# A change to a kernel

A Trainium2 kernel in raw Bass. Each change is traced through the code before it is run; then its result is given, and at the end why.

## The inputs

From the reference program:

~~~python
D_MODEL = 1024
BATCH = 1
SEQ = 512
DEPTH = 2
DEC_BATCH = 8
DEC_SEQ = 8
PAST_LEN = 1024
PAGE_SIZE = 128
N_A = DEPTH // 2
N_B = DEPTH - N_A
DN_HEADS = 6
DN_DK = 128
DN_DV = 128
DN_CONV = 4
DN_CHUNK = 64
DN_QKV = DN_HEADS * (2 * DN_DK + DN_DV)
DN_WIDTH = DN_HEADS * DN_DV
SB_HEADS = 12
SB_DH = 64
SB_WIDTH = SB_HEADS * SB_DH
SB_BIAS_INIT = -9.0
Q_BLOCK = 128
N_MEM = 256
MEM_HEADS = 4
MEM_DH = 64
MEM_WIDTH = MEM_HEADS * MEM_DH
D_FF = 2816
FFN_CONV = 3
EPS = 1e-6
A_DN_COLS = DN_QKV + DN_WIDTH + 2 * DN_HEADS
A_IN_COLS = A_DN_COLS + MEM_WIDTH
A_MIX = DN_WIDTH + MEM_WIDTH
B_IN_COLS = SB_WIDTH + MEM_WIDTH
B_MIX = SB_WIDTH + MEM_WIDTH
kernel_name = "yoco_deltanet_stickbreaking_decoder_step"
~~~

The reference program's inputs, by name, type and shape:

~~~text
x_prompt: float32 [1, 512, 1024]
x_sample: float32 [8, 8, 1024]
mem_prompt: float32 [1, 256, 1024]
cache_k: float32 [80, 128, 12, 64]
cache_v: float32 [80, 128, 12, 64]
page_table: int32 [8, 8]
cache_mem_k: float32 [2, 8, 256, 4, 64]
cache_mem_v: float32 [2, 8, 256, 4, 64]
state_dn: float32 [1, 8, 6, 128, 128]
state_dn_conv: float32 [1, 8, 3, 2304]
state_ffn_conv: float32 [2, 8, 2, 5632]
norm_mix_pre: float32 [2, 1024]
norm_mix_post: float32 [2, 1024]
norm_ffn_pre: float32 [2, 1024]
norm_ffn_post: float32 [2, 1024]
w_in_a: float32 [1, 1024, 3340]
w_out_a: float32 [1, 1024, 1024]
dn_conv_w: float32 [1, 4, 2304]
dn_a_log: float32 [1, 6]
dn_dt_bias: float32 [1, 6]
dn_o_gain: float32 [1, 128]
kv_norm: float32 [1024]
w_kv: float32 [1024, 1536]
w_in_b: float32 [1, 1024, 1024]
w_out_b: float32 [1, 1024, 1024]
sb_bias: float32 [1, 12]
mem_norm: float32 [2, 1024]
w_mem_kv: float32 [2, 1024, 512]
ffn_w_up: float32 [2, 1024, 5632]
ffn_conv_w: float32 [2, 3, 5632]
ffn_conv_b: float32 [2, 5632]
ffn_w_down: float32 [2, 2816, 1024]
~~~

## The kernel

This version passes the check below. Parts that the changes do not touch are left out, as marked.

~~~python
from contextlib import ExitStack
import numpy as np
import concourse.bass as bass
from concourse import mybir
from concourse.alu_op_type import AluOpType as ALU
ACT = mybir.ActivationFunctionType
F32 = mybir.dt.float32
F32R = mybir.dt.float32r
I32 = mybir.dt.int32
AX_X = mybir.AxisListType.X
P = 128
D_MODEL = 1024
KD = D_MODEL // P
SEQ = 512
DEC_B, DEC_T = 8, 8
NS = DEC_B * DEC_T
NT = SEQ + NS
# ... lines 18 to 20 left out
DN_TAPS, FF_TAPS = 4, 3
FF = 2816 // P
SB_H, DH = 12, 64
SBC = SB_H * DH // P
MEMC = 2
N_MEM = 256
PAGES = 8
NC = PAGES + 1
QC = 2 * DEC_T
ZW = PAGES * P + NS
SLOT = KD * P
THIRDS = [KD, KD, FF - 2 * KD]
# ... lines 33 to 38 stand in the diff
CH = ARENA // NT
LEVELS = 7
LEVELS_S = 3
class Steps:
    def __init__(self, sem, names):
        self.sem, self.names, self.n, self.next = sem, names, len(names), 0
    def mark(self, name):
        assert self.names[self.next % self.n] == name, (name, self.names[self.next % self.n])
        self.next += 1
        return 1
    def at(self, name, turn=0):
        return (turn + 1) * self.n + self.names.index(name) + 1
    def skip(self, eng, turn, *names):
        for name in names:
            self.mark(name)
        before = self.at(names[0], turn) - 1
        if before:
            eng.wait_ge(self.sem, before)
        eng.sem_inc(self.sem, len(names))
# ... lines 58 to 89 left out
def build(nc, d):
    with ExitStack() as ctx:
        def sb(name, *shape, dt=F32):
            return ctx.enter_context(nc.sbuf_tensor(name, list(shape), dt))
        def sem(name):
            return ctx.enter_context(nc.semaphore(name))
        PB = ctx.enter_context(nc.psum_tensor("PB", [P, 8, 512], F32))
        hT = sb("hT", P, KD, NT)
        at = nc.sbuf_base
        arena = sb("arena", P, ARENA)
        BIG, MIX, XN = (QKV + DN_H), (QKV + DN_H) + KD, (QKV + DN_H) + 2 * KD
        big = arena[:, 0:BIG * NT]
        allv = arena[:, 0:CH * NT].rearrange("p (c n) -> p c n", n=NT)
        mixT, xnT = allv[:, BIG:MIX, :], allv[:, MIX:XN, :]
# ... lines 104 to 106 left out
        membuf = sb("membuf", P, 4 * SLOT)
        wparts = nc.alloc_sbuf_tensor_at("wparts", [P, 2, 2, SLOT], F32R, offset=mb_at)
        mkv = sb("mkv", P, 2, 2, 2, N_MEM)
        mq = sb("mq", P, MEMC, NT)
# ... lines 111 to 116 left out
        ffw = sb("ffw", P, 2, 2 * FF, FF_TAPS + 1)
# ... lines 118 to 136 left out
        for layer in range(2):
# ... lines 138 to 146 left out
        nalog, vmax, vsum, vrec = small[:, 14:20], small[:, 20:24], small[:, 24:28], small[:, 28:32]
# ... lines 148 to 152 left out
        acc = kvr[:, o:o + 2 * NT].rearrange("p (a n) -> p a n", a=2)
        o += 2 * NT
        gate = kvr[:, o:o + NT]
        kvT = kvr[:, 0:SBC * NT].rearrange("p (c n) -> p c n", c=SBC)
        o = SBC * NT
        vtok = kvr[:, o:o + NCH * SBC * P].rearrange("p (t n) -> p t n", t=NCH)
        o += NCH * SBC * P
# ... lines 160 to 164 left out
        sq_ready, sq_summed, rstd_ready, normed = sem("sq_ready"), sem("sq_summed"), sem("rstd_ready"), sem("normed")
        dve_own, act_own, pool_own = sem("dve_own"), sem("act_own"), sem("pool_own")
        conv_done, tail_kept, gated = sem("conv_done"), sem("tail_kept"), sem("gated")
        y_ready, pads_ready, pads_zeroed = sem("y_ready"), sem("pads_ready"), sem("pads_zeroed")
        stored = sem("stored")
        state_in = sem("state_in")
# ... lines 171 to 177 stand in the diff
            eng.dma_start(out, src).then_inc(stored, 16)
            n_stored[0] += 16
        class Own:
            def __init__(self, s):
                self.sem, self.value = s, 0
            def inc(self):
# ... lines 184 to 254 left out
        dn_s = steps("dns", dn_table(LEVELS_S, True))
# ... lines 256 to 270 left out
        def act_stats(act, name, src, n=NT, after=None):
            j = stat[name] - 1
            for k in range(KD):
                if j * KD + k >= 2:
                    act.wait_ge(sq_summed, j * KD + k - 1)
                if after:
                    act.wait_ge(hid, HID[after] - KD + k + 1)
# ... lines 278 to 287 left out
            nc.scalar.activation(rstd[:, 0:n], rstd[:, 0:n], ACT.Exp, scale=-0.5).then_inc(rstd_ready, 1)
        def dve_apply(dve, stat_name, name, src, dst, n=NT):
# ... lines 290 to 320 left out
        def act_xhi(act, name, ready):
            x, h, _ = PLACE[name]
            for c in range(dict(XSPLIT)[name]):
                ready(c)
                nc.scalar.activation(h[:, c, :], x[:, c, :], ACT.Copy).then_inc(xhi, 1)
# ... lines 326 to 364 left out
        def pe_plain(pe, name, x, n=NT, swap=False, count=2, first=0):
            u0 = UNIT0[name] + first
            def unit(i, k):
# ... lines 368 to 374 left out
                else:
                    for t in range(-(-n // P)):
                        m = min(P, n - t * P)
                        dst = PB[0:m, k, t * P:(t + 1) * P] if t < 4 else PB[0:m, 2 + k, 0:P]
# ... lines 379 to 389 left out
        def act_evac(act, name, place, count, first=0, scale=1.0, func=ACT.Copy, split=True, split_end=True):
            u0 = UNIT0[name] + first
            def turn(i, ahead):
                for k in range(2):
                    act.wait_ge(unit_done, 2 * i + (u0 + k + 1))
                    for dst, src in place(i, k):
                        last = nc.scalar.activation(dst, src, func, scale=scale)
                    last.then_inc(evacuated, 1)
                    if ahead:
                        act_hi(act, name, i, k, first + 2)
# ... lines 400 to 414 left out
        def act_down(act, name):
            u0 = UNIT0[name]
            def turn(i, end):
                for m in range(2):
                    for third in range(3):
                        w = 3 * m + third
                        act.wait_ge(unit_done, 6 * i + (u0 + w + 1))
                        if third == 2:
                            for b in range(2):
                                last = nc.scalar.activation(row(downv, 2 * i + m, b * HALF, (b + 1) * HALF),
                                                            PB[:, 2 * b + m, 0:HALF], ACT.Copy)
                            last.then_inc(evacuated, 3)
                        if not (end and w >= 4):
                            act_hi(act, name, 3 * i, w % 2, w // 2 * 2 + 2)
            with act.Fori(0, KD // 2 - 1) as i:
                turn(i, False)
            turn(KD // 2 - 1, True)
        conv_base = {"in_a": 0, "up0": QKV, "up1": QKV + 2 * FF}
        def scalar_of(a, c, j):
            return a[:, bass.ds(c, 1), j:j + 1].rearrange("p a b -> p (a b)")
        def act_conv(act, name, taps, units):
            pad, u0, cb = taps - 1, UNIT0[name], conv_base[name]
            with act.Fori(0, units // 2) as i:
                for k in range(2):
                    act.wait_ge(unit_done, 2 * i + (u0 + k + 1))
                    act.wait_ge(conv_done, 2 * i + (cb + k + 1))
                    act.wait_ge(tail_kept, 2 * i + (cb + k + 1))
                    nc.scalar.activation(rawp[:, k, pad:pad + HALF], PB[:, k, 0:HALF], ACT.Copy)
                    nc.scalar.activation(rawp[:, k, pad + HALF:pad + SEQ], PB[:, 2 + k, 0:SEQ - HALF], ACT.Copy)
                    nc.scalar.activation(raws[:, k, :, pad:pad + DEC_T],
# ... lines 445 to 460 stand in the diff
            base = dv.value
            with dve.Fori(0, units // 2) as i:
                own = 0
                for k in range(2):
                    dve.wait_ge(evacuated, 2 * i + (u0 + k + 1))
                    dve.wait_ge(pads_ready, 2 * i + (cb + k + 1))
                    dve.wait_ge(gated, 2 * i + (cb + k + 1))
                    dve.wait_ge(y_ready, i + (cb // 2 + 1))
                    for tap in range(taps):
                        w = scalar_of(wts, 2 * i + k, tap)
                        xp, xs = rawp[:, k, tap:tap + SEQ], raws[:, k, :, tap:tap + DEC_T]
                        ap_, as_ = acc[:, k, 0:SEQ], acc[:, k, SEQ:NT].rearrange("p (b t) -> p b t", b=DEC_B)
# ... lines 473 to 483 left out
                    last.then_inc(conv_done, 1)
                if name != "in_a":
                    dve.wait_ge(gated, 2 * i + (cb + 3))
                    dve.wait_ge(conv_done, 2 * i + (cb + 4))
                    nc.vector.scalar_tensor_tensor(out=row(bigv, i), in0=acc[:, 1, :],
                                                   scalar=scalar_of(ffw[:, int(name[-1]), :, :], 2 * i + 1, FF_TAPS),
                                                   in1=gate, op0=ALU.add, op1=ALU.mult).then_inc(y_ready, 1)
                else:
                    dve.sem_inc(y_ready, 1)
            dv.value = base + (units // 2) * (2 * (taps - 1))
        def pool_conv(pool, name, taps, units):
            pad, cb, u0 = taps - 1, conv_base[name], UNIT0[name]
            st = cstate[:, 0:units * DEC_B * pad].rearrange("p (c b n) -> p c b n", c=units, b=DEC_B)
            ne = cnew[:, 0:units * (DEC_B + 1) * pad].rearrange("p (c b n) -> p c b n", c=units, b=DEC_B + 1)
            with pool.Fori(0, units // 2) as i:
                for k in range(2):
                    pool.wait_ge(conv_done, 2 * i + (cb + k + 1))
                    pool.wait_ge(tail_kept, 2 * i + (cb + k + 1))
                    nc.gpsimd.tensor_copy(raws[:, k, :, 0:pad],
                                          st[:, bass.ds(2 * i + k, 1), :, :].rearrange("p a b n -> p (a b) n")).then_inc(pads_ready, 1)
# ... lines 504 to 517 left out
                    last = nc.tensor.matmul(baP[0:m, t, :], PLACE["in_a"][0][:, c, t * P:t * P + m], wba[:, c, :],
                                            start=c == 0, stop=c == KD - 1)
# ... lines 520 to 528 left out
        def act_tokens(act):
# ... lines 530 to 532 left out
            nc.scalar.activation(nalog, alog, ACT.Exp).then_inc(tk_act, 1)
# ... lines 534 to 597 left out
        def dn_pe(pe, s, c, before, levels, T, sample):
# ... lines 599 to 675 left out
            if not sample:
                for g in G:
                    wait("act", f"wt{g}")
                    for h in range(3 * g, 3 * g + 3):
                        dst = bank(2 + g)[:, h - 3 * g, :]
# ... lines 681 to 684 left out
                for g in G:
                    wait("act", f"vn{g}")
                    for h in range(3 * g, 3 * g + 3):
                        dst = bank(4 + g)[:, h - 3 * g, :]
# ... lines 689 to 697 left out
            else:
                wait("pool", "qd")
                wait("dve", "vb1")
                for h in range(DN_H):
# ... lines 702 to 706 left out
                    dst = PB[0:T, 2 + h % 2, 0:P]
# ... lines 708 to 712 left out
                    dst = bank(4 + h // 3, P, T)[:, h % 3, :]
# ... lines 714 to 728 left out
        def dn_act(act, s, c, before, levels, T, sample, cols):
# ... lines 730 to 776 left out
            for g in G:
                wait("pe", f"os{g}")
                nc.scalar.activation(heads(ro, g, P, T), bank(g, P, T), ACT.Ln, bias=epsc, scale=1.0 / P).then_inc(S_, mark(f"ol{g}"))
            for g in G:
                wait("act", f"ol{g}")
                nc.scalar.activation(heads(ro, g, P, T), heads(ro, g, P, T), ACT.Exp, scale=-0.5).then_inc(S_, mark(f"or{g}"))
        def dn_dve(dve, s, c, before, levels, T, sample, cols, out):
# ... lines 784 to 839 left out
            else:
                for h in range(DN_H):
# ... lines 842 to 844 left out
                    nc.vector.tensor_tensor(vmask, vnew[0:T, h, :].unsqueeze(1).to_broadcast([T, DEC_B, P]),
                                            same8[0:T, 0:T:DEC_T].unsqueeze(2).to_broadcast([T, DEC_B, P]),
                                            ALU.mult).then_inc(S_, mark(f"vm{h}"))
# ... lines 848 to 889 left out
        def dn_cols(c):
            def f(part, g):
                r = bigv[:, DN_H * part + 3 * g:DN_H * part + 3 * g + 3, :]
                return r[:, :, SEQ:NT] if isinstance(c, int) else r[:, :, bass.ds(c * P, P)]
            return f
        def dn_run(eng, e, fn, extra):
            eng.sem_inc(dn_p[e].sem, dn_p[e].n)
            eng.sem_inc(dn_s[e].sem, dn_s[e].n)
            with eng.Fori(0, NCH) as c:
                fn(eng, dn_p, c, (dn_p, c - 1), LEVELS, P, False, *extra(c))
            fn(eng, dn_s, NCH, (dn_p, NCH - 1), LEVELS_S, NS, True, *extra(NCH))
# ... lines 901 to 936 stand in the diff
                    for mc in range(2):
# ... lines 938 to 950 stand in the diff
                    for f in range(MEMC):
                        last = nc.tensor.matmul(PB[32 * b:32 * b + 32, 0, 0:N_MEM], qmblk[:, f, 4 * g + b, :],
                                                km[:, b, f, :], start=f == 0, stop=f == MEMC - 1)
                last.then_inc(s["pe"].sem, s["pe"].mark("sc"))
                pe.wait_ge(s["dve"].sem, s["dve"].at("pn", g))
                for x in range(2):
                    last = nc.tensor.transpose(PB[:, 2, x * P:(x + 1) * P], prob[:, 0, x * P:(x + 1) * P], ident)
                last.then_inc(s["pe"].sem, s["pe"].mark("tr"))
                pe.wait_ge(s["act"].sem, s["act"].at("tc", g))
                for b in range(4):
                    for f in range(MEMC):
                        for mc in range(2):
                            last = nc.tensor.matmul(PB[:, 6, (f * 4 + b) * QC:(f * 4 + b + 1) * QC],
                                                    vm[:, b, mc, f * P:(f + 1) * P],
                                                    probT[:, mc, 32 * b + QC * f:32 * b + QC * f + QC],
                                                    start=mc == 0, stop=mc == 1)
# ... lines 967 to 987 stand in the diff
                act.wait_ge(s["dve"].sem, s["dve"].at("mx", g))
                if g:
                    act.wait_ge(s["pe"].sem, s["pe"].at("av", g - 1))
                nc.scalar.activation(prob[:, 0, :], PB[:, 0, 0:N_MEM], ACT.Exp, bias=vmax[:, 0:1],
                                     accum_out=vsum[:, 0:1]).then_inc(s["act"].sem, s["act"].mark("e0"))
                act.wait_ge(s["pe"].sem, s["pe"].at("tr", g))
                nc.scalar.activation(probT[:, 0:2, :], PB[:, 2, 0:2 * P].rearrange("p (x t) -> p x t", x=2),
                                     ACT.Copy).then_inc(s["act"].sem, s["act"].mark("tc"))
                act.wait_ge(s["pe"].sem, s["pe"].at("av", g))
                for e in range(2):
                    for f in range(MEMC):
                        last = nc.scalar.activation(
                            mixT[64 * e:64 * e + 64, 6 + f, SEQ + 32 * g:SEQ + 32 * g + 32].rearrange("p (b t) -> p b t", b=4),
                            PB[64 * e:64 * e + 64, 6, f * 64:(f + 1) * 64].rearrange("p (b x) -> p b x", b=4)[:, :, 8 * e:8 * e + 8],
                            ACT.Copy)
                    last.then_inc(s["act"].sem, s["act"].mark(f"o{e}"))
        def dve_mem(dve, layer):
# ... lines 1005 to 1015 stand in the diff
                                        ALU.mult).then_inc(s["dve"].sem, s["dve"].mark("pn"))
            s = ss_
            dve.sem_inc(s["dve"].sem, s["dve"].n)
            for g in G:
                dve.wait_ge(s["pe"].sem, s["pe"].at("sc", g))
                nc.vector.tensor_reduce(vmax[:, 0:1], PB[:, 0, 0:N_MEM], AX_X, ALU.max, negate=True).then_inc(
                    s["dve"].sem, s["dve"].mark("mx"))
                dve.wait_ge(s["act"].sem, s["act"].at("e0", g))
                nc.vector.reciprocal(vrec[:, 0:1], vsum[:, 0:1]).then_inc(s["dve"].sem, s["dve"].mark("rc"))
                dve.wait_ge(s["dve"].sem, s["dve"].at("rc", g))
                nc.vector.tensor_scalar(prob[:, 0, :], prob[:, 0, :], vrec[:, 0:1], None, ALU.mult).then_inc(
                    s["dve"].sem, s["dve"].mark("pn"))
        def pool_mem(pool, layer):
            s, ss_ = ma[layer]
            pool.sem_inc(ss_["pool"].sem, ss_["pool"].n)
            for h in range(4):
                e = h % 2
                last = nc.gpsimd.tensor_copy(qmblk[64 * e:64 * e + 64, h // 2, :, 8 * h:8 * h + 8],
                                             mq[64 * e:64 * e + 64, h // 2, SEQ:NT].rearrange("p (b t) -> p b t", b=DEC_B))
# ... lines 1035 to 1042 stand in the diff
            dve="z0 m0 s0 z1 m1 s1 d0 d1", pool="v qk"))
        zoff = [0, 512, 896, 1152]
        sbs = xs_[:, 0:4608]
        zP = [sbs[:, 0:1280], sbs[:, 1280:2560]]
        sP = [sbs[:, 2560:3840], membuf[:, 0:1280]]
        qst, kst = membuf[:, 1280:1792], membuf[:, 1792:2304]
        vstP = membuf[:, 2304:2816].rearrange("p (j n) -> p j n", j=NCH)
# ... lines 1050 to 1055 left out
        def pe_sbp(pe):
            s = spr["pe"]
            def scores(i):
                pe.wait_ge(spr["pool"].sem, spr["pool"].at("qk", i - 1))
                for j in range(NCH):
                    for e in range(2):
                        last = nc.tensor.matmul(region(e, j), kst[64 * e:64 * e + 64, j * P:(j + 1) * P],
                                                qst[64 * e:64 * e + 64, j * P:SEQ], start=True, stop=True)
                last.then_inc(s.sem, s.mark("z"))
            def turn(i, end):
                for e in range(2):
                    pe.wait_ge(spr["dve"].sem, spr["dve"].at(f"s{e}", i))
                    for j in range(NCH):
                        r = region(e, j)
                        nc_after = list(range(j + 1, NCH))
                        last = nc.tensor.matmul(r, suffix, zreg(sP[e], j), start=True, stop=not nc_after)
                        for jj in nc_after:
                            last = nc.tensor.matmul(r[:, (jj - j) * P:], ones, zreg(sP[e], jj), start=False,
                                                    stop=jj == NCH - 1)
                    last.then_inc(s.sem, s.mark(f"c{e}"))
                for e in range(2):
                    pe.wait_ge(spr["act"].sem, spr["act"].at(f"w{e}", i))
                    if e == 0:
                        pe.wait_ge(spr["pool"].sem, spr["pool"].at("v", i))
                    for j in range(NCH):
                        last = nc.tensor.matmul(PB[64 * e:64 * e + 64, 6, j * P:SEQ], vstP[:, j, 64 * e:64 * e + 64],
                                                zreg(zP[e], j), start=j == 0, stop=j == NCH - 1)
                    last.then_inc(s.sem, s.mark(f"v{e}"))
                    if e == 0 and end:
                        s.skip(pe, i, "z")
                    elif e == 0:
                        pe.wait_ge(spr["dve"].sem, spr["dve"].at("d1", i))
                        scores(i + 1)
# ... lines 1089 to 1094 left out
        def act_sbp(act):
            s = spr
            act.sem_inc(s["act"].sem, s["act"].n)
            with act.Fori(0, SBC) as i:
                for e in range(2):
                    act.wait_ge(s["dve"].sem, s["dve"].at(f"m{e}", i))
                    nc.scalar.activation(sP[e], sP[e], ACT.Exp).then_inc(s["act"].sem, s["act"].mark(f"e{e}"))
                    act.wait_ge(s["act"].sem, s["act"].at(f"e{e}", i))
                    nc.scalar.activation(sP[e], sP[e], ACT.Ln, bias=onec).then_inc(s["act"].sem, s["act"].mark(f"l{e}"))
                for e in range(2):
                    act.wait_ge(s["dve"].sem, s["dve"].at(f"d{e}", i))
                    nc.scalar.activation(zP[e], zP[e], ACT.Exp).then_inc(s["act"].sem, s["act"].mark(f"w{e}"))
                act.wait_ge(s["pe"].sem, s["pe"].at("v1", i))
                nc.scalar.activation(mixT[:, bass.ds(i, 1), 0:SEQ].rearrange("p a n -> p (a n)"), PB[:, 6, :],
                                     ACT.Copy).then_inc(s["act"].sem, s["act"].mark("o"))
        def dve_sbp(dve):
            s = spr
            dve.sem_inc(s["dve"].sem, s["dve"].n)
            with dve.Fori(0, SBC) as i:
                for e in range(2):
                    dve.wait_ge(s["pe"].sem, s["pe"].at("v1" if e else "z", i - 1))
                    bias = biash[:, bass.ds(2 * i + e, 1)]
# ... lines 1117 to 1129 left out
        def pool_sbp(pool):
# ... lines 1131 to 1134 left out
            def values(i):
                pool.wait_ge(spr["pe"].sem, spr["pe"].at("v1", i - 1))
                nc.gpsimd.tensor_copy(vstP, vtok[:, :, bass.ds(i * P, P)]).then_inc(s.sem, s.mark("v"))
# ... lines 1138 to 1144 left out
        ssm = steps("sbs", dict(pe="t0 t1 z t2 t3 t4 v r", act="t0 z0 t2 z1 t4 e0 l0 e1 l1 o m w0 w1",
                                dve="t1 k0 m0 t3 k1 m1 s0 c0 s1 c1 d0 d1", pool="q"))
        kpage = big[:, 0:PAGES * SBC * P].rearrange("p (c n) -> p c n", c=PAGES)
        vpage = big[:, PAGES * SBC * P:2 * PAGES * SBC * P].rearrange("p (c n) -> p c n", c=PAGES)
        k_in, v_in = sem("k_in"), sem("v_in")
# ... lines 1150 to 1166 left out
        def pe_sbs(pe):
            s, S = ssm, ssm["pe"]
# ... lines 1169 to 1177 left out
            def turn(b, x, now, after):
                if now:
                    pe.wait_ge(s["act"].sem, s["act"].at("w1", b - 1))
                    transpose(b, x, 0)
                    transpose(b, x, 1)
                else:
                    S.skip(pe, b, "t0", "t1")
                if after:
                    pe.wait_ge(k_in, b * (16 * PAGES) + 32 * PAGES)
                    pe.wait_ge(s["pool"].sem, s["pool"].at("q", b))
                    for w, (f0, f1) in enumerate(SETS):
                        for span in range(3):
                            for f in range(f0, f1):
                                g = f - f0
                                if span < 2:
                                    rhs = kpage[:, 4 * span:4 * span + 4, f * P:(f + 1) * P]
                                    dst = PB[32 * g:32 * g + 32, 2 * w + span, :].rearrange("p (c n) -> p c n", c=4)
                                else:
                                    rhs, dst = kvT[:, f, SEQ:NT], PB[32 * g:32 * g + 32, 4, w * NS:(w + 1) * NS]
                                last = nc.tensor.matmul(dst, qs[:, f, :], rhs, start=True, stop=True)
                    last.then_inc(S.sem, S.mark("z"))
                else:
                    S.skip(pe, b, "z")
                if not now:
                    return S.skip(pe, b, "t2", "t3", "t4", "v", "r")
                for u in (2, 3, 4):
                    e = "act" if u % 2 == 0 else "dve"
                    pe.wait_ge(s[e].sem, s[e].at(f"t{u - 2}", b))
                    transpose(b, x, u)
                pe.wait_ge(s["act"].sem, s["act"].at("t4", b))
                pe.wait_ge(s["dve"].sem, s["dve"].at("t3", b))
                pe.wait_ge(v_in, b * (16 * PAGES) + 16 * PAGES)
                for w, (f0, f1) in enumerate(SETS):
                    for c in range(NC):
                        for f in range(f0, f1):
                            g, n = f - f0, P if c < PAGES else NS
                            v = vpage[:, c, f * P:(f + 1) * P] if c < PAGES else vnew64[0:NS, f * P:(f + 1) * P]
                            last = nc.tensor.matmul(PB[32 * g:32 * g + 32, 7, w * P:(w + 1) * P],
                                                    wT[0:n, c, w * P + 32 * g:w * P + 32 * g + 32], v,
                                                    start=c == 0, stop=c == NC - 1)
                last.then_inc(S.sem, S.mark("v"))
                pe.wait_ge(s["act"].sem, s["act"].at("o", b))
                for w in range(2):
                    last = nc.tensor.transpose(PB[:, 5, w * P:w * P + SROWS[w]], oS[0:SROWS[w], w * P:(w + 1) * P],
                                               ident[0:SROWS[w], 0:SROWS[w]])
                last.then_inc(S.sem, S.mark("r"))
# ... lines 1224 to 1229 left out
        def act_sbs(act):
            s, S = ssm, ssm["act"]
            def turn(b, x, now, after):
# ... lines 1233 to 1241 left out
                def scores(w):
                    if not after:
                        return S.skip(act, b, f"z{w}")
                    r = SROWS[w]
                    wait("pe", "z")
                    nc.scalar.activation(zn[w][:, 0:PAST], PB[0:r, 2 * w:2 * w + 2, :].rearrange("p a n -> p (a n)"),
                                         ACT.Identity, bias=sbias[0:r, w:w + 1])
                    nc.scalar.activation(zn[w][:, PAST:ZW], PB[0:r, 4, w * NS:(w + 1) * NS], ACT.Identity,
                                         bias=sbias[0:r, w:w + 1]).then_inc(S.sem, S.mark(f"z{w}"))
# ... lines 1251 to 1255 left out
                for w in range(2):
# ... lines 1257 to 1260 left out
                    nc.scalar.activation(sS[w], sS[w], ACT.Exp).then_inc(S.sem, S.mark(f"e{w}"))
                    wait("act", f"e{w}")
                    nc.scalar.activation(sS[w], sS[w], ACT.Ln, bias=onec[0:SROWS[w], :]).then_inc(S.sem, S.mark(f"l{w}"))
                if now:
                    wait("pe", "v")
                    nc.scalar.activation(oS[:, 0:P], PB[:, 7, 0:P], ACT.Copy)
                    nc.scalar.activation(oS[0:P // 2, P:2 * P], PB[0:P // 2, 7, P:2 * P], ACT.Copy).then_inc(S.sem, S.mark("o"))
# ... lines 1268 to 1273 left out
                    last.then_inc(S.sem, S.mark("m"))
                else:
                    S.skip(act, b, "o", "m")
                for w in range(2):
# ... lines 1278 to 1281 left out
                    nc.scalar.activation(zn[w], zn[w], ACT.Exp).then_inc(S.sem, S.mark(f"w{w}"))
            sbs_run(act, turn)
        def dve_sbs(dve):
            s, S = ssm, ssm["dve"]
            def turn(b, x, now, after):
                zn = zSb[1 - x]
                wait = lambda e, name: dve.wait_ge(s[e].sem, s[e].at(name, b))
                for w, u in enumerate((1, 3)):
                    if now:
                        wait("pe", f"t{u}")
                        for dst, src in sbs_t_evac(u):
                            last = nc.vector.tensor_copy(dst, src)
                        last.then_inc(S.sem, S.mark(f"t{u}"))
                    else:
                        S.skip(dve, b, f"t{u}")
                    if not after:
                        S.skip(dve, b, f"k{w}", f"m{w}")
                        continue
                    wait("act", f"z{w}")
                    nc.vector.tensor_tensor(zn[w][:, PAST:ZW], zn[w][:, PAST:ZW],
                                            strict8[0:SROWS[w], bass.ds((b + 1) * NS, NS)], ALU.add).then_inc(
                                                S.sem, S.mark(f"k{w}"))
                    wait("dve", f"k{w}")
                    nc.vector.tensor_scalar(sS[w], zn[w], 40.0, None, ALU.min).then_inc(S.sem, S.mark(f"m{w}"))
                if not after:
                    return S.skip(dve, b, "s0", "c0", "s1", "c1", "d0", "d1")
                for w in range(2):
                    wait("act", f"l{w}")
                    nc.vector.tensor_tensor(sS[w], sS[w], zn[w], ALU.max).then_inc(S.sem, S.mark(f"s{w}"))
                    wait("dve", f"s{w}")
                    back = sS[w][:, ::-1]
                    nc.vector.tensor_tensor_scan(back, back, back, 0.0, ALU.add, ALU.max).then_inc(S.sem, S.mark(f"c{w}"))
                for w in range(2):
                    wait("dve", f"c{w}")
                    nc.vector.tensor_tensor(zn[w], zn[w], sS[w], ALU.subtract).then_inc(S.sem, S.mark(f"d{w}"))
            sbs_run(dve, turn)
        def pool_sbs(pool):
            S = ssm["pool"]
            def queries(b):
                nc.gpsimd.tensor_copy(qs[:, :, 0:QC], qblk[:, :, bass.ds(b, 1), :].rearrange("p f a x -> p f (a x)")).then_inc(
                    S.sem, S.mark("q"))
            queries(0)
            with pool.Fori(0, DEC_B - 1) as b:
                pool.wait_ge(ssm["pe"].sem, ssm["pe"].at("z", b - 1))
# ... lines 1326 to 1369 left out
        def _(act):
            act.sem_inc(gated, 2)
            nc.scalar.preload_act_table_set(EXP_LN)
            act.wait_ge(zeroed, 1)
            act.wait_ge(mem_loaded, MEM_LOADS)
            act_stats(act, "mem", mixT, N_MEM)
            act.wait_ge(loaded, LOADS)
            act_stats(act, "mix_pre0", hT)
            for layer in range(2):
                for which in range(2):
                    act_evac(act, f"mem{layer}", mem_place(layer, which), 2, first=2 * which, split=False, split_end=False)
                if layer == 0:
                    act_xhi(act, "in_a", normed_chunk(act, "mix_pre0"))
# ... lines 1383 to 1388 stand in the diff
            act.wait_ge(conv_done, 2 + QKV)
            act.wait_ge(tail_kept, 2 + QKV)
            nc.scalar.preload_act_table_set(EXP_LN)
            dn_run(act, "act", dn_act, lambda c: (dn_cols(c),))
            act_mem(act, 0)
            for k in range(2):
                act_hi(act, "out_a", 0, k)
            act.wait_ge(dn_s["dve"].sem, dn_s["dve"].at("oz1"))
            act.wait_ge(ma[0][1]["act"].sem, ma[0][1]["act"].at("o1", 1))
# ... lines 1398 to 1400 left out
            for layer in range(2):
                if layer:
# ... lines 1403 to 1407 left out
                    act_evac(act, "in_b", chunked(mixT), SBC, scale=DH ** -0.5)
                    act_evac(act, "in_b", chunked(mq), 2, first=SBC, scale=DH ** -0.5, split=False, split_end=False)
# ... lines 1410 to 1413 left out
                        act_hi(act, "out_b", 0, k)
                    act.wait_ge(ssm["act"].sem, ssm["act"].at("m", DEC_B - 1))
                    act_xhi(act, "out_b", lambda c: None)
                    act_evac(act, "out_b", chunked(outv), KD)
                    act_stats(act, "mix_post1", outv)
                    act.wait_ge(kv_stored, 16 * 3)
# ... lines 1420 to 1425 stand in the diff
                    act.wait_ge(y_ready, y0 + (c + 1 if c < 18 else FF))
                    if c == 2:
                        act.wait_ge(unit_done, UNIT0[f"down{layer}"])
                    if c == 18:
                        act.wait_ge(tail_kept, 2 + conv_base[f"up{layer}"] + 2 * FF)
                act_xhi(act, f"down{layer}", gated_chunk)
                act_down(act, f"down{layer}")
                nc.scalar.preload_act_table_set(EXP_LN)
                act_stats(act, f"ffn_post{layer}", downv)
        @block.vector
        def _(dve):
            dve.sem_inc(conv_done, 2)
            dve.sem_inc(y_ready, 1)
# ... lines 1439 to 1447 left out
            dve.wait_ge(evacuated, UNIT0["in_a"] + UNITS["in_a"])
            dve.wait_ge(gated, 2 + QKV)
# ... lines 1450 to 1467 left out
        def _(pool):
# ... lines 1469 to 1473 left out
            pool.sem_inc(tail_kept, 2)
# ... lines 1475 to 1487 left out
            pool.wait_ge(gated, 2 + QKV)
            pool.wait_ge(conv_done, 2 + QKV)
# ... lines 1490 to 1494 left out
            pool.wait_ge(dn_s["dve"].sem, dn_s["dve"].at("oz1"))
# ... lines 1496 to 1500 left out
            for layer in range(2):
                if layer:
# ... lines 1503 to 1514 left out
                    pool.wait_ge(ma[1][1]["pe"].sem, ma[1][1]["pe"].at("av", 1))
# ... lines 1516 to 1525 left out
                nc.gpsimd.memset(rawp[:, :, 0:FF_TAPS - 1], 0.0).then_inc(pads_zeroed, 1)
# ... lines 1527 to 1538 left out
        def _(sp):
            def load(s, dst, src):
                sp.dma_start(dst, src).then_inc(s, 16)
# ... lines 1542 to 1547 left out
            def feed(name, first=0, count=None):
                n = UNITS[name] if count is None else count
                def pair(i, first):
                    u0, s0 = UNIT0[name] + first, SPLIT0[name] + first
                    own = first > 0 or not isinstance(i, int)
                    for k in range(2):
                        if (name if own else AFTER.get(name)) in PLAIN:
                            sp.wait_ge(unit_done, 2 * i + (u0 + k - 1))
                        elif u0:
                            sp.wait_ge(lo_ready, 2 * i + (s0 + k - 1))
                        r = 2 * i + (u0 + k)
                        src = d["w8"][r] if isinstance(r, int) else d["w8"][bass.ds(r, 1), :, :].rearrange("a p n -> p (a n)")
                        sp.dma_start(ring[:, k, :], src).then_inc(w_full[k], 16)
# ... lines 1561 to 1580 left out
            feed("in_a")
            sp.wait_ge(evacuated, UNIT0["in_a"])
            store(sp, d["o_mkv"], mkv[:, :, :, :, :].rearrange("p l w c n -> p (l w c n)"))
            feed("out_a", count=2)
            sp.wait_ge(unit_done, UNIT0["out_a"])
            for h in range(2):
                sp.dma_start(S8[h], d["state_dn"][h]).then_inc(s8_in[h], 16)
            sp.wait_ge(dn_p["dve"].sem, dn_p["dve"].at("s5", NCH - 1))
            store(sp, d["o_dns_p"], Sst[:, :, :])
            for h in range(DN_H):
                sp.wait_ge(dn_s["dve"].sem, dn_s["dve"].at(f"sn{h}"))
                sp.dma_start(d["o_dns_s"][h], S8[h % 2]).then_inc(s8_out, 16)
                if h + 2 < DN_H:
                    sp.wait_ge(s8_out, 16 * (h + 1))
# ... lines 1595 to 1621 stand in the diff
            sp.dma_start(d["o_v"], vtok[:, :, :]).then_inc(kv_stored, 16)
# ... lines 1623 to 1634 stand in the diff
            sp.wait_ge(hid, HID["ffn_post1"])
            store(sp, d["o_y"].rearrange("c p n -> p c n"), hT[:, :, :])
            sp.wait_ge(kv_stored, 16 * 3)
            sp.wait_ge(stored, n_stored[0])
def kernel(**inputs):
    from concourse.bacc import Bacc
# ... lines 1641 to 1718 left out
~~~

## The check

Each version is built for the chip and then run in the instruction-level simulator with its race detector on. The run must end, and the outputs must be finite and agree with the reference within bounds. A version can fail by a data race, a semaphore race, a deadlock, NaN or inf, wrong values, a read of memory that it has not written, or a refusal by the build. The simulator fills memory that was never written with NaN and refuses most reads of bytes that still belong to an earlier tile.

## Change 1, to the kernel above

~~~diff
--- before.py
+++ after.py
@@ -33,6 +33,7 @@
 NEG = -1.0e30
 EPS = 1e-6
 EXP_LN = "natural_log_exp_and_others"
+SILU, GELU = "silu_and_others", "gelu_apprx_tanh_and_others"
 NCH = SEQ // P
 KVR = SBC * NT + NCH * SBC * P + SBC * P
 ARENA = (QKV + DN_H + 2 * KD) * NT + KVR
@@ -171,7 +172,7 @@
         zeroed = sem("zeroed")
         tk_pe, tk_act, tk_dve = sem("tk_pe"), sem("tk_act"), sem("tk_dve")
         kv_stored, mkv_stored, queries = sem("kv_stored"), sem("mkv_stored"), sem("queries")
-        mem_in = sem("mem_in")
+        mem_in = [sem("mem_in0"), sem("mem_in1")]
         hid = sem("hid")
         n_stored = [0]
         def store(eng, out, src):
@@ -445,16 +446,15 @@
                                          PB[:, 2 + k, SEQ - HALF:HALF].rearrange("p (b t) -> p b t", b=DEC_B),
                                          ACT.Copy).then_inc(evacuated, 1)
                     act_hi(act, name, i, k, 2)
-                    if name == "in_a":
+                if name == "in_a":
+                    for k in range(2):
                         act.wait_ge(conv_done, 2 * i + (cb + k + 3))
                         nc.scalar.activation(row(bigv, 2 * i + k), acc[:, k, :], ACT.Silu).then_inc(gated, 1)
-                    elif k == 0:
-                        act.wait_ge(conv_done, 2 * i + (cb + k + 3))
-                        act.wait_ge(y_ready, i + (cb // 2 + 1))
-                        nc.scalar.activation(gate, acc[:, k, :], ACT.Gelu_apprx_tanh,
-                                             bias=scalar_of(ffw[:, int(name[-1]), :, :], 2 * i, FF_TAPS)).then_inc(gated, 1)
-                    else:
-                        act.sem_inc(gated, 1)
+                else:
+                    act.wait_ge(conv_done, 2 * i + (cb + 3))
+                    act.wait_ge(y_ready, i + (cb // 2 + 1))
+                    nc.scalar.activation(gate, acc[:, 0, :], ACT.Gelu_apprx_tanh,
+                                         bias=scalar_of(ffw[:, int(name[-1]), :, :], 2 * i, FF_TAPS)).then_inc(gated, 2)
         def dve_conv(dve, name, taps, units):
             cb, u0 = conv_base[name], UNIT0[name]
             wts = dnw if name == "in_a" else ffw[:, int(name[-1]), :, :]
@@ -901,36 +901,36 @@
         ma = {}
         for layer in range(2):
             ma[layer] = (steps(f"map{layer}", dict(
-                pe="sc tr av", act="e0 e1 e2 e3 tc o", dve="mx rc pn", pool="st")),
+                pe="tr sc av", act="tc e0 e1 e2 e3 o", dve="mx rc pn", pool="st")),
                 steps(f"mas{layer}", dict(pe="sc tr av", act="e0 tc o0 o1", dve="mx rc pn", pool="qz")))
         xs_ = xflat
         prob = xs_[:, 0:1024].rearrange("p (h m) -> p h m", h=4)
         probT = xs_[:, 1024:2048].rearrange("p (x t) -> p x t", x=8)
         mqst = xs_[:, 2048:2048 + MEMC * P].rearrange("p (c t) -> p c t", c=MEMC)
-        km = membuf[:, 0:2048].rearrange("p (b c m) -> p b c m", b=4, c=MEMC)
-        vm = membuf[:, 2048:4096].rearrange("p (b c f) -> p b c f", b=4, c=2)
+        memkv = [(a[:, 0:2048].rearrange("p (b c m) -> p b c m", b=4, c=MEMC),
+                  a[:, 2048:4096].rearrange("p (b c f) -> p b c f", b=4, c=2)) for a in (membuf, big[:, 7168:11264])]
         def pe_mem(pe, layer):
             sp_, ss_ = ma[layer]
             mk, mv = mkv[:, layer, 0, :, :], mkv[:, layer, 1, :, :]
-            s = sp_
-            pe.sem_inc(s["pe"].sem, s["pe"].n)
-            with pe.Fori(0, NCH) as t:
+            s, S = sp_, sp_["pe"]
+            def scores(t):
                 pe.wait_ge(s["pool"].sem, s["pool"].at("st", t))
-                pe.wait_ge(s["act"].sem, s["act"].at("e3", t - 1))
-                pe.wait_ge(s["dve"].sem, s["dve"].at("mx", t - 1))
                 for x in range(4):
                     e, f = x // 2, x % 2
                     last = nc.tensor.matmul(PB[:, e, f * N_MEM:(f + 1) * N_MEM], mqst[64 * e:64 * e + 64, f, :],
                                             mk[64 * e:64 * e + 64, f, :], start=True, stop=True)
-                last.then_inc(s["pe"].sem, s["pe"].mark("sc"))
+                last.then_inc(S.sem, S.mark("sc"))
+            def turn(t, end):
                 pe.wait_ge(s["dve"].sem, s["dve"].at("pn", t))
-                pe.wait_ge(s["act"].sem, s["act"].at("tc", t - 1))
                 for x in range(8):
                     last = nc.tensor.transpose(PB[:, 2 + x // 4, (x % 4) * P:(x % 4 + 1) * P],
                                                prob[:, x // 2, (x % 2) * P:(x % 2 + 1) * P], ident)
-                last.then_inc(s["pe"].sem, s["pe"].mark("tr"))
+                last.then_inc(S.sem, S.mark("tr"))
+                if end:
+                    S.skip(pe, t, "sc")
+                else:
+                    scores(t + 1)
                 pe.wait_ge(s["act"].sem, s["act"].at("tc", t))
-                pe.wait_ge(s["act"].sem, s["act"].at("o", t - 1))
                 for x in range(4):
                     e, f = x // 2, x % 2
                     h = 2 * f + e
@@ -938,13 +938,20 @@
                         last = nc.tensor.matmul(PB[64 * e:64 * e + 64, 6, f * P:(f + 1) * P],
                                                 mv[:, mc, h * DH:(h + 1) * DH], probT[:, 2 * x + mc, :],
                                                 start=mc == 0, stop=mc == 1)
-                last.then_inc(s["pe"].sem, s["pe"].mark("av"))
+                last.then_inc(S.sem, S.mark("av"))
+            S.skip(pe, -1, "tr")
+            scores(0)
+            S.skip(pe, -1, "av")
+            with pe.Fori(0, NCH - 1) as t:
+                turn(t, False)
+            turn(NCH - 1, True)
             s = ss_
             pe.sem_inc(s["pe"].sem, s["pe"].n)
             pe.wait_ge(s["pool"].sem, s["pool"].at("qz"))
             for g in G:
+                km, vm = memkv[g]
                 pe.wait_ge(sp_["act"].sem, sp_["act"].at("o", NCH - 1))
-                pe.wait_ge(mem_in, 16 * 2 * (2 * layer + g + 1))
+                pe.wait_ge(mem_in[g], 32 * (layer + 1))
                 if g:
                     pe.wait_ge(s["act"].sem, s["act"].at("o1", 0))
                 for b in range(4):
@@ -967,21 +974,31 @@
                 last.then_inc(s["pe"].sem, s["pe"].mark("av"))
         def act_mem(act, layer):
             s, ss_ = ma[layer]
-            act.sem_inc(s["act"].sem, s["act"].n)
-            with act.Fori(0, NCH) as t:
-                act.wait_ge(s["dve"].sem, s["dve"].at("mx", t))
-                act.wait_ge(s["pe"].sem, s["pe"].at("tr", t - 1))
-                for h in range(4):
-                    nc.scalar.activation(prob[:, h, :], PB[:, h // 2, (h % 2) * N_MEM:(h % 2 + 1) * N_MEM], ACT.Exp,
-                                         bias=vmax[:, h:h + 1], accum_out=vsum[:, h:h + 1]).then_inc(
-                                             s["act"].sem, s["act"].mark(f"e{h}"))
-                act.wait_ge(s["pe"].sem, s["pe"].at("tr", t))
-                act.wait_ge(s["pe"].sem, s["pe"].at("av", t - 1))
-                nc.scalar.activation(probT[:, :, :], PB[:, 2:4, :].rearrange("p a (x t) -> p (a x) t", t=P),
-                                     ACT.Copy).then_inc(s["act"].sem, s["act"].mark("tc"))
-                act.wait_ge(s["pe"].sem, s["pe"].at("av", t))
-                nc.scalar.activation(mixT[:, 6:8, bass.ds(t * P, P)], PB[:, 6, 0:2 * P].rearrange("p (f t) -> p f t", f=2),
-                                     ACT.Copy).then_inc(s["act"].sem, s["act"].mark("o"))
+            S = s["act"]
+            def turn(t, now, after):
+                if now:
+                    act.wait_ge(s["pe"].sem, s["pe"].at("tr", t))
+                    nc.scalar.activation(probT[:, :, :], PB[:, 2:4, :].rearrange("p a (x t) -> p (a x) t", t=P),
+                                         ACT.Copy).then_inc(S.sem, S.mark("tc"))
+                else:
+                    S.skip(act, t, "tc")
+                if after:
+                    act.wait_ge(s["dve"].sem, s["dve"].at("mx", t + 1))
+                    for h in range(4):
+                        nc.scalar.activation(prob[:, h, :], PB[:, h // 2, (h % 2) * N_MEM:(h % 2 + 1) * N_MEM], ACT.Exp,
+                                             bias=vmax[:, h:h + 1], accum_out=vsum[:, h:h + 1]).then_inc(S.sem, S.mark(f"e{h}"))
+                else:
+                    S.skip(act, t, "e0", "e1", "e2", "e3")
+                if now:
+                    act.wait_ge(s["pe"].sem, s["pe"].at("av", t))
+                    nc.scalar.activation(mixT[:, 6:8, bass.ds(t * P, P)], PB[:, 6, 0:2 * P].rearrange("p (f t) -> p f t", f=2),
+                                         ACT.Copy).then_inc(S.sem, S.mark("o"))
+                else:
+                    S.skip(act, t, "o")
+            turn(-1, False, True)
+            with act.Fori(0, NCH - 1) as t:
+                turn(t, True, True)
+            turn(NCH - 1, True, False)
             s = ss_
             act.sem_inc(s["act"].sem, s["act"].n)
             for g in G:
@@ -1005,11 +1022,10 @@
             s, ss_ = ma[layer]
             dve.sem_inc(s["dve"].sem, s["dve"].n)
             with dve.Fori(0, NCH) as t:
-                dve.wait_ge(s["pe"].sem, s["pe"].at("sc", t))
-                dve.wait_ge(s["act"].sem, s["act"].at("e3", t - 1))
+                dve.wait_ge(s["pe"].sem, s["pe"].at("sc", t - 1))
                 nc.vector.tensor_reduce(vmax, PB[:, 0:2, :].rearrange("p a (e m) -> p (a e) m", e=2), AX_X, ALU.max,
                                         negate=True).then_inc(s["dve"].sem, s["dve"].mark("mx"))
-                dve.wait_ge(s["act"].sem, s["act"].at("e3", t))
+                dve.wait_ge(s["act"].sem, s["act"].at("e3", t - 1))
                 nc.vector.reciprocal(vrec, vsum).then_inc(s["dve"].sem, s["dve"].mark("rc"))
                 dve.wait_ge(s["dve"].sem, s["dve"].at("rc", t))
                 nc.vector.tensor_tensor(prob, prob, vrec.unsqueeze(2).to_broadcast([P, 4, N_MEM]),
@@ -1035,8 +1051,9 @@
             last.then_inc(ss_["pool"].sem, ss_["pool"].mark("qz"))
             pool.wait_ge(ss_["pool"].sem, ss_["pool"].at("qz"))
             pool.sem_inc(s["pool"].sem, s["pool"].n)
-            with pool.Fori(0, NCH) as t:
-                pool.wait_ge(s["pe"].sem, s["pe"].at("sc", t - 1))
+            nc.gpsimd.tensor_copy(mqst, mq[:, :, 0:P]).then_inc(s["pool"].sem, s["pool"].mark("st"))
+            with pool.Fori(1, NCH) as t:
+                pool.wait_ge(s["pe"].sem, s["pe"].at("sc", t - 2))
                 nc.gpsimd.tensor_copy(mqst, mq[:, :, bass.ds(t * P, P)]).then_inc(s["pool"].sem, s["pool"].mark("st"))
         spr = steps("sbp", dict(
             pe="c0 c1 v0 z v1", act="e0 l0 e1 l1 w0 w1 o",
@@ -1383,6 +1400,7 @@
             for k in range(2):
                 act_hi(act, "in_a", 0, k)
             act_tokens(act)
+            nc.scalar.preload_act_table_set(SILU)
             act_conv(act, "in_a", DN_TAPS, QKV)
             act_evac(act, "in_a", chunked(bigv, QKV), DN_H, first=QKV, func=ACT.Silu)
             act_evac(act, "in_a", chunked(mq), 2, first=QKV + DN_H, scale=DH ** -0.5, split=False, split_end=False)
@@ -1420,6 +1438,7 @@
                 act_stats(act, f"ffn_pre{layer}", hT, after=f"mix_post{layer}")
                 act_xhi(act, f"up{layer}", normed_chunk(act, f"ffn_pre{layer}"))
                 act.wait_ge(pads_zeroed, layer + 2)
+                nc.scalar.preload_act_table_set(GELU)
                 act_conv(act, f"up{layer}", FF_TAPS, 2 * FF)
                 def gated_chunk(c):
                     y0 = 1 + conv_base[f"up{layer}"] // 2
@@ -1595,27 +1614,28 @@
                     sp.dma_start(S8[h % 2], d["state_dn"][h + 2]).then_inc(s8_in[h % 2], 16)
             sp.wait_ge(s8_out, 16 * DN_H)
             def mem_load(layer, g):
+                km, vm = memkv[g]
                 sp.dma_start(km[:, :, :, :].rearrange("p b c m -> p b (c m)"),
-                             d["cache_mk"][layer, 4 * g:4 * g + 4].rearrange("b p n -> p b n")).then_inc(mem_in, 16)
+                             d["cache_mk"][layer, 4 * g:4 * g + 4].rearrange("b p n -> p b n")).then_inc(mem_in[g], 16)
                 sp.dma_start(vm[:, :, :, :].rearrange("p b c m -> p b (c m)"),
-                             d["cache_mv"][layer, 4 * g:4 * g + 4].rearrange("b p n -> p b n")).then_inc(mem_in, 16)
+                             d["cache_mv"][layer, 4 * g:4 * g + 4].rearrange("b p n -> p b n")).then_inc(mem_in[g], 16)
             mem_load(0, 0)
-            sp.wait_ge(ma[0][1]["pe"].sem, ma[0][1]["pe"].at("av", 0))
+            sp.wait_ge(dn_s["dve"].sem, dn_s["dve"].at("oz1"))
             mem_load(0, 1)
             feed("out_a", first=2, count=KD - 2)
             feed("up0")
             feed("down0")
             feed("v")
             feed("k")
-            def page_loads(b):
+            def page_loads(b, cache, dst, signal, used=None, turn=0):
                 at = [sp.value_load(pages[0:1, b * PAGES + j:b * PAGES + j + 1] if isinstance(b, int)
                                     else pages[0:1, bass.ds(b * PAGES + j, 1)],
-                                    min_val=0, max_val=d["kpages"].shape[0] - 1) for j in range(PAGES)]
-                for cache, dst, s, used, turn in (("kpages", kpage, k_in, "z", b - 2), ("vpages", vpage, v_in, "v", b - 1)):
-                    if not isinstance(b, int):
-                        sp.wait_ge(ssm["pe"].sem, ssm["pe"].at(used, turn))
-                    for j in range(PAGES):
-                        sp.dma_start(dst[:, j, :], d[cache][bass.ds(at[j], 1), :, :].rearrange("a p n -> p (a n)")).then_inc(s, 16)
+                                    min_val=0, max_val=d[cache].shape[0] - 1) for j in range(PAGES)]
+                if used:
+                    sp.wait_ge(ssm["pe"].sem, ssm["pe"].at(used, turn))
+                for j in range(PAGES):
+                    sp.dma_start(dst[:, j, :], d[cache][bass.ds(at[j], 1), :, :].rearrange("a p n -> p (a n)")).then_inc(
+                        signal, 16)
             feed("in_b")
             sp.wait_ge(evacuated, UNIT0["in_b"])
             sp.dma_start(d["o_k"], kvT[:, :, :]).then_inc(kv_stored, 16)
@@ -1623,12 +1643,16 @@
             sp.dma_start(d["o_vs"], vnew64[0:NS, :]).then_inc(kv_stored, 16)
             sp.wait_ge(unit_done, UNIT0["out_b"])
             mem_load(1, 0)
+            mem_load(1, 1)
             feed("out_b", count=2)
-            page_loads(0)
-            sp.wait_ge(ma[1][1]["pe"].sem, ma[1][1]["pe"].at("av", 0))
-            mem_load(1, 1)
-            with sp.Fori(1, DEC_B) as b:
-                page_loads(b)
+            page_loads(0, "kpages", kpage, k_in)
+            sp.wait_ge(ma[1][1]["pe"].sem, ma[1][1]["pe"].at("av", 1))
+            page_loads(0, "vpages", vpage, v_in)
+            page_loads(1, "kpages", kpage, k_in, "z", -1)
+            with sp.Fori(1, DEC_B - 1) as b:
+                page_loads(b + 1, "kpages", kpage, k_in, "z", b - 1)
+                page_loads(b, "vpages", vpage, v_in, "v", b - 1)
+            page_loads(DEC_B - 1, "vpages", vpage, v_in, "v", DEC_B - 2)
             feed("out_b", first=2, count=KD - 2)
             feed("up1")
             feed("down1")
~~~

### Trace

1. The hunks, in order.
 - Constants: two activation set names, `SILU` and `GELU`.
 - `mem_in` becomes two semaphores.
 - `act_conv`: both PSUM evacuations of a pair come before the gate. In the `up` case one activation increments `gated` by 2.
 - Memory attention: step tables reordered, and `memkv[1]` placed in `big[:, 7168:11264]`. PE, ACT, DVE and Pool are pipelined one tile ahead, over banks 0-3 and 6, `prob`, `probT`, `mqst`, `vmax`, `vsum`.
 - Two `preload_act_table_set` calls.
 - SP: `mem_load` order and waits, and `page_loads` split into separate k and v calls.

2. `act_conv`, `in_a` (cb=0). `conv_done`, `tail_kept` and `gated` start at 2, `y_ready` at 1.
 - Trip i=0: ACT needs `conv_done` >= 1 and 2, both met at once. It evacuates k=0 and k=1, then waits for 3 and 4.
 - DVE conv k needs `evacuated`, `pads_ready`, `gated` >= k+1 (met) and `y_ready` >= 1 (met). ACT waits for convs that depend, on ACT's side, only on work it has already issued.
 - Trip i=4: DVE needs `gated` >= 9 for k=0. After trip 3 the value is 10.
 - Last trip i=8: ACT waits for `conv_done` 19 and 20, and there are 2+18=20. It ends with `gated`=20, which the later `2 + QKV` waits expect.

3. `act_conv`, `up0` (cb=18). Could the joint increment of 2 release DVE too early?
 - At entry `gated`=20 and `y_ready`=10.
 - Trip 0: DVE convs need `gated` >= 19 and 20, both met. ACT's gate needs `conv_done` >= 21 (conv k=0) and `y_ready` >= 10. DVE's product needs `gated` >= 21, which comes with 22, after the gate activation has completed.
 - Trip 1: convs need 21 and 22, so `acc[:, 0]` has been read. `y_ready` >= 11 shows that the previous product finished with `acc[:, 1]` and `gate`.
 - An engine increment above 1 also appears in `last.then_inc(evacuated, 3)`. The old `sem_inc` on the ACT sequencer is gone, so one completing instruction gives both counts.

4. Memory semaphores. PE table `tr sc av`, n=3.
 - `S.skip(pe, -1, "tr")` gives 1, `scores(0)` 2, and the `av` skip waits for 2 and gives 3.
 - Turn 0: tr=4, sc=5 (scores 1), av=6. Last turn t=3: tr=13, the skipped sc waits for 13 and gives 14, av=15.
 - ACT table, n=6: turn -1 gives tc=1, e0..e3=2..5, and o waits for 5 and gives 6. Turn 0: tc=7, e=8..11 (tile 1), o=12. The end value is 30 = `at("o", 3)`, which PE's sample stage waits for.
 - DVE at t=0 waits for sc -1 = 2 and e3 -1 = 5, the right producers.
 - Pool adds 1, then the first copy makes `st`=2=`at("st", 0)`. At t=1 it waits for sc -1 = 2, so scores 0 has read `mqst`.

5. Buffers across the pipeline.
 - Banks 0-1: scores(t+1) follows PE's wait on pn t. pn follows e3 of tile t, and mx t precedes it, so both readers are done.
 - Banks 2-3: tr(t+1) follows PE's own wait on tc t.
 - Bank 6: the wait on `o` t-1 was removed. PE waits for tc t = 6t+7, and ACT's o of t-1 is count 6t+6 on the same semaphore, so the copy out is included.
 - `prob`: e(t+1) comes after ACT's wait on tr t. `probT`: tc t comes after ACT's wait on av t-1, made for o.
 - `vmax`: mx t+1 follows e3 t. `vsum`: e(t+1) waits for mx t+1, counted after rc t.

6. Can this cycle hang? Tr t needs pn t, which needs e3 of t from ACT's previous turn. Tc t needs tr t. Mx t+1 needs scores t+1, which PE issues after tr t without waiting for tc. Av t then needs tc t. Every wait points backward, so there is no cycle.

7. First-trip waits removed. `scores(0)` no longer waits for ACT and DVE to enter the phase, and the first `mqst` copy no longer waits for PE.
 - Does anything still read banks 0-1 or `xs_`? Layer 0: Pool waits for `dn_s` `oz1`. ACT's `ol` reads `bank(g)`; `or` waits for `ol`. The `oz` lines are left out, as is the end of `dn_pe`, so the last PE read of that part of `xs_` is not printed.
 - Layer 1: Pool's copy reads `mq`, whose writers are the evacuations of the last `in_b` units, so the wait that covers `mq` covers those banks and the matmuls too. That Pool wait is in left-out lines. The old first wait was met by a bare `sem_inc`, which the Trainium skill (PSUM) does not accept as a completion signal for engine work, so it gave little order of its own.

8. `memkv[1]`. `big` holds 24*576=13824 columns, so 7168:11264 fits; it covers chunks 12 to 19 (v and the first z chunks).
 - Layer 0: SP waits for `oz1` before loading, the last use of z. PE's `mem_in[1]` >= 32 is exactly one pair of loads. `up0` writes `bigv` only after `out_a`, which follows PE's `av`.
 - Layer 1: the load follows `unit_done` at `out_b`, where the old code already loaded `vpage` (6144:12288) over those columns. kpage 0:6144 does not overlap. The vpage 0 load waits for `av` 1, after the sample reads. `mem_in[g]` >= 64 is met by the second pair.

9. Page loads.
 - k(1) waits z -1, whose prologue reads page set 0 with `k_in` >= 128. Trip b=1: k(2) waits z 0, v(1) waits v 0. Trip b=6: k(7) waits z 5, v(6) waits v 5. The last v(7) waits v 6.
 - Each reuse follows its reader, and PE's turn b-1 needs only k(b) and v(b-1), both issued earlier. SP's wait on `av` 1 precedes `z`; Pool's layer 1 code waits for that same `av` too. There is no deadlock.

10. Activation sets. The Trainium skill names a separate gelu_apprx_tanh set; it does not list a silu set, so `SILU` rests on the builder knowing the name. Copy is filler in every set, so `act_hi` and the evacuations work under either. `EXP_LN` is preloaded again before the next Exp or Ln.

11. Weighing. No fault is met on any printed line. The riskiest new access is the DMA into `big[:, 7168:11264]` in layer 0, closed by `sp.wait_ge(dn_s["dve"].sem, dn_s["dve"].at("oz1"))`. Left over are the unseen order behind the first `mqst` copy and the set name. The forecast is a pass.

Verdict before the run: it passes the check (chance of passing: 82 in 100).

### Result

The version passed the check.

## Why change 1 passed

A near version failed with a semaphore race:

~~~text
SemaphoreRace: PE (I-1142) waits for semaphore $133 mem_in >= 32, which can be met by SP (I-7983) (incremented it to 16), SP (I-7984) (incremented it to 32) and also by SP (I-7986) (incremented it to 48), SP (I-7987) (incremented it to 64): on hardware the wait may pass after either.
~~~

From that version to this one:

~~~diff
--- before.py
+++ after.py
@@ -173,5 +173,5 @@
         tk_pe, tk_act, tk_dve = sem("tk_pe"), sem("tk_act"), sem("tk_dve")
         kv_stored, mkv_stored, queries = sem("kv_stored"), sem("mkv_stored"), sem("queries")
-        mem_in = sem("mem_in")
+        mem_in = [sem("mem_in0"), sem("mem_in1")]
         hid = sem("hid")
         n_stored = [0]
@@ -952,5 +952,5 @@
                 km, vm = memkv[g]
                 pe.wait_ge(sp_["act"].sem, sp_["act"].at("o", NCH - 1))
-                pe.wait_ge(mem_in, 16 * 2 * (2 * layer + g + 1))
+                pe.wait_ge(mem_in[g], 32 * (layer + 1))
                 if g:
                     pe.wait_ge(s["act"].sem, s["act"].at("o1", 0))
@@ -1617,7 +1617,7 @@
                 km, vm = memkv[g]
                 sp.dma_start(km[:, :, :, :].rearrange("p b c m -> p b (c m)"),
-                             d["cache_mk"][layer, 4 * g:4 * g + 4].rearrange("b p n -> p b n")).then_inc(mem_in, 16)
+                             d["cache_mk"][layer, 4 * g:4 * g + 4].rearrange("b p n -> p b n")).then_inc(mem_in[g], 16)
                 sp.dma_start(vm[:, :, :, :].rearrange("p b c m -> p b (c m)"),
-                             d["cache_mv"][layer, 4 * g:4 * g + 4].rearrange("b p n -> p b n")).then_inc(mem_in, 16)
+                             d["cache_mv"][layer, 4 * g:4 * g + 4].rearrange("b p n -> p b n")).then_inc(mem_in[g], 16)
             mem_load(0, 0)
             sp.wait_ge(dn_s["dve"].sem, dn_s["dve"].at("oz1"))
~~~

The change could most easily have broken at the memory-cache loads. Before it, `mem_load(0, 1)` stood behind `sp.wait_ge(ma[0][1]["pe"].sem, ma[0][1]["pe"].at("av", 0))`. PE had therefore passed `mem_in` >= 32 before the second pair could add anything. With a buffer per `g`, that wait becomes one on `oz1`, which says nothing of PE's wait, so four DMAs of 16 can be in flight together.

The near version kept one `mem_in`. Its message names PE (I-1142) waiting for 32, SP (I-7983, I-7984) raising it to 16 and 32, and SP (I-7986, I-7987) raising it to 48 and 64. By those counts they are the pairs for `g` = 0 and `g` = 1. The rule is in the message and in the Trainium skill's DMA page: engine completions of a later DMA can fill the count of an earlier one, so one semaphore belongs to each in-flight slot. On a chip PE could read stale `km` or `vm` (not run).

`mem_in[g]` with `pe.wait_ge(mem_in[g], 32 * (layer + 1))` separates them: in layer 0 only one pair can reach 32. In layer 1 both pairs follow `sp.wait_ge(unit_done, UNIT0["out_b"])`, after PE's layer 0 waits, so 64 has one meaning too.

The trace in hindsight. Step 8 came nearest to deciding it: "PE's `mem_in[1]` >= 32 is exactly one pair of loads" recounts correctly as 2 × 16, and 64 follows in layer 1. It did not say why one shared semaphore would fail once the `av` 0 wait went, and step 11 ranked the write into `big` as riskiest, closing it by `oz1`; that line orders memory, not the count. The other recounted values hold: tr=13 and av=15, ACT's 30, `big`'s 13824 columns, `k_in` 128.

Steps 7 and 8 rested on left-out lines (the end of `dn_pe`, the `oz` lines, Pool's layer 1 wait). The pass settles those doubts for the simulator, and step 10's set name for the build.

To carry over. When a change removes the wait on the consumer between two groups of DMAs so that both can be in flight, check that each group has its own semaphore wherever a wait counts only the first group, since such a threshold on a shared one can be met by the later group's increments.
